# A change to a kernel

A Trainium2 kernel in raw Bass. Each change is traced through the code before it is run; then its result is given, and at the end why.

## The inputs

From the reference program:

~~~python
D_MODEL = 1024
BATCH = 1
SEQ = 256
DEPTH = 2
CHUNK = 64
Q_BLOCK = 128
D_FF = 2816
C_CONV = 512
CONV_WIDTH = 31
N_HEADS = 8
NOPE_DIM = 64
ROPE_DIM = 32
QK_DIM = NOPE_DIM + ROPE_DIM
V_DIM = 64
Q_LORA = 256
KV_LORA = 256
ROPE_THETA = 10000.0
EPS = 1e-6
D_IN = 2 * C_CONV + Q_LORA + KV_LORA + ROPE_DIM + 2 * D_MODEL
kernel_name = 'hybrid_conformer_mla_gated'
_drawn_inputs = setup_inputs
def setup_inputs(seed: int = 0) -> dict:
    key = jax.random.key(seed)
    ks = jax.random.split(key, 32)
    def nrm(k, shape, fan_in):
        return jax.random.normal(k, shape, jnp.float32) * fan_in ** -0.5
    def gain(k, shape):
        return 1.0 + 0.05 * jax.random.normal(k, shape, jnp.float32)
    def small(k, shape, s):
        return s * jax.random.normal(k, shape, jnp.float32)
    x = jax.random.normal(ks[0], (BATCH, SEQ, D_MODEL), jnp.float32)
    offset = jax.random.randint(ks[1], (BATCH, 1), 0, 1024, dtype=jnp.int32)
    positions = offset + jnp.arange(SEQ, dtype=jnp.int32)[None, :]
    return {
        'x': x,
        'positions': positions,
        'ffn1_norm': gain(ks[2], (DEPTH, D_MODEL)),
        'ffn1_w_gate': nrm(ks[3], (DEPTH, D_MODEL, D_FF), D_MODEL),
        'ffn1_w_up': nrm(ks[4], (DEPTH, D_MODEL, D_FF), D_MODEL),
        'ffn1_w_down': nrm(ks[5], (DEPTH, D_FF, D_MODEL), D_FF),
        'mix_norm': gain(ks[6], (DEPTH, D_MODEL)),
        'w_in': nrm(ks[7], (DEPTH, D_MODEL, D_IN), D_MODEL),
        'gate_bias': small(ks[8], (DEPTH, 2, D_MODEL), 0.1),
        'conv_w': nrm(ks[9], (DEPTH, CONV_WIDTH, C_CONV), CONV_WIDTH),
        'conv_b': small(ks[10], (DEPTH, C_CONV), 0.02),
        'conv_ln_g': gain(ks[11], (DEPTH, C_CONV)),
        'conv_ln_b': small(ks[12], (DEPTH, C_CONV), 0.02),
        'w_conv_out': nrm(ks[13], (DEPTH, C_CONV, D_MODEL), C_CONV),
        'cq_norm': gain(ks[14], (DEPTH, Q_LORA)),
        'ckv_norm': gain(ks[15], (DEPTH, KV_LORA)),
        'w_uq': nrm(ks[16], (DEPTH, Q_LORA, N_HEADS * QK_DIM), Q_LORA),
        'w_ukv': nrm(ks[17], (DEPTH, KV_LORA, N_HEADS * (NOPE_DIM + V_DIM)), KV_LORA),
        'q_norm': gain(ks[18], (DEPTH, QK_DIM)),
        'k_norm': gain(ks[19], (DEPTH, QK_DIM)),
        'w_mla_out': nrm(ks[20], (DEPTH, N_HEADS * V_DIM, D_MODEL), N_HEADS * V_DIM),
        'w_out': nrm(ks[21], (DEPTH, D_MODEL, D_MODEL), D_MODEL),
        'ffn2_norm': gain(ks[22], (DEPTH, D_MODEL)),
        'ffn2_w_gate': nrm(ks[23], (DEPTH, D_MODEL, D_FF), D_MODEL),
        'ffn2_w_up': nrm(ks[24], (DEPTH, D_MODEL, D_FF), D_MODEL),
        'ffn2_w_down': nrm(ks[25], (DEPTH, D_FF, D_MODEL), D_FF),
    }
def setup_inputs(seed=0):
    import zlib
    import numpy as np
    out = dict(_drawn_inputs(seed))
    spreads = {}
    factors = {'gate_bias': 3.198,
     'conv_b': 2.993,
     'conv_ln_b': 6.404,
     'cq_norm': 8.0,
     'ckv_norm': 7.192,
     'q_norm': 8.0,
     'k_norm': 8.0}
    for name, (base, spread) in spreads.items():
        noise = np.random.default_rng([zlib.crc32(name.encode()), seed]).standard_normal(out[name].shape)
        drawn = base * np.exp(spread * noise) if base else spread * noise
        out[name] = __import__('jax').numpy.asarray(drawn.astype(out[name].dtype))
    for name, factor in factors.items():
        out[name] = (out[name] * factor).astype(out[name].dtype)
    return out
~~~

## The kernel

This version passes the check below. Parts that the changes do not touch are left out, as marked.

~~~python
from contextlib import ExitStack
import numpy as np
import concourse.bass as bass
from concourse import mybir
ALU = mybir.AluOpType
ACT = mybir.ActivationFunctionType
AX = mybir.AxisListType
F32 = mybir.dt.float32
F32R = mybir.dt.float32r
BF16 = mybir.dt.bfloat16
I32 = mybir.dt.int32
P = 128
DEPTH = 2
D = 1024
SEQ = 256
TT = SEQ // P
KD = D // P
F = 2816
FC = 256
NCH = F // FC
C = 512
CT = C // P
W = 31
H = 8
NOPE, ROPE, VD = 64, 32, 64
QK = NOPE + ROPE
# ... lines 27 to 35 left out
UNIT = 4 * PR
RAW = 3
RING = 6
LEAD = 5
U_FFN = 3 * NCH
U_MIX = 24
U_LAYER = 2 * U_FFN + U_MIX
UB = (0, U_FFN + U_MIX)
UM = U_FFN
# ... lines 45 to 56 left out
V_LG = V_CB + CT
V_LB = V_LG + CT
V_CQ = V_LB + CT
V_CKV = V_CQ + 2
V_QK = V_CKV + 2
V_N = V_QK + 2
def unit_gu(f, c, h):
    if isinstance(c, int) and c == 0:
        return UB[f] + h
    return (c - 1) * 3 + (UB[f] + 2 + h)
def unit_down(f, c):
    if isinstance(c, int) and c == NCH - 1:
        return UB[f] + U_FFN - 1
    return c * 3 + (UB[f] + 4)
# ... lines 71 to 76 left out
def trunk(nc, a):
    with ExitStack() as ctx:
        def sb(name, shape, dt=F32):
            return ctx.enter_context(nc.sbuf_tensor(name, shape, dt))
        def sem(name):
            return ctx.enter_context(nc.semaphore(name))
        raw = sb("raw", [P, RAW, UNIT])
        whi = sb("whi", [P, RING, UNIT], F32R)
        wlo = sb("wlo", [P, RING, UNIT], F32R)
        x = sb("x", [P, TT, D])
        hThi = sb("hThi", [P, KD, SEQ], F32R)
        hTlo = sb("hTlo", [P, KD, SEQ], F32R)
        gThi = sb("gThi", [P, 4, SEQ], F32R)
        gTlo = sb("gTlo", [P, 4, SEQ], F32R)
        htok = sb("htok", [P, TT * D])
        gain = sb("gain", [P, D])
# ... lines 93 to 96 left out
        cacc = sb("cacc", [P, CT, SEQ])
        qkT = sb("qkT", [P, 2, 2 * SEQ])
        pT = sb("pT", [P, 2, 3 * P])
        bias = sb("bias", [P, C])
        mask = sb("mask", [P, SEQ])
        ident = sb("ident", [P, P])
# ... lines 103 to 108 stand in the diff
        small = sb("small", [P, 96 + TT * ROPE])
        expo = sb("expo", [P, 1])
        zero = sb("zero", [P, C], BF16)
        ss = small[:, 0:2]
        ms = small[:, 2:4]
        rs = small[:, 4:6]
# ... lines 115 to 123 left out
        sgate = gates[:, 0, 0:TT * FC].rearrange("p (t f) -> p t f", t=TT)
        gu = gates[:, 1, 0:TT * FC].rearrange("p (t f) -> p t f", t=TT)
        pr = gates[:, :, 2 * D - PR:2 * D]
        junk = gates[:, :, 0:H * QK]
        qtok = htok[:, 0:TT * H * QK].rearrange("p (t h d) -> p t h d", t=TT, h=H)
        otok = gain[:, :].rearrange("p (t n) -> p t n", t=TT)
        diag = qkT[:, 0, 0:SEQ].rearrange("p (t n) -> p t n", t=TT)
        tail = htok[:, TT * H * QK:TT * D]
# ... lines 132 to 137 stand in the diff
        wlo_ready = sem("wlo_ready")
        unit_free = sem("unit_free")
# ... lines 140 to 145 stand in the diff
        const_ready = sem("const_ready")
        dve_const = sem("dve_const")
        rope_step = sem("rope_step")
        trig_ready = sem("trig_ready")
        x_new = sem("x_new")
        sq_ready = sem("sq_ready")
        ms_ready = sem("ms_ready")
        rs_ready = sem("rs_ready")
        h_ready = sem("h_ready")
        ntr = sem("ntr")
        nhi = sem("nhi")
        nlo = sem("nlo")
        gu_done = sem("gu_done")
        silu_ready = sem("silu_ready")
        gu_ready = sem("gu_ready")
        gtr = sem("gtr")
        ghi = sem("ghi")
        glo = sem("glo")
# ... lines 164 to 223 left out
        stored = sem("stored")
        wg = (a["ffn1_w_gate"], a["ffn2_w_gate"])
        wu = (a["ffn1_w_up"], a["ffn2_w_up"])
        wd = (a["ffn1_w_down"], a["ffn2_w_down"])
        norms = (a["ffn1_norm"], a["mix_norm"], a["ffn2_norm"])
        def unit_waits(eng, l, u):
            eng.wait_ge(wlo_ready, l * U_LAYER + u + (RAW + 1))
        def unit_released(eng, l, u):
            eng.wait_ge(unit_free, l * U_LAYER + u + (RING + 1))
        def per_ffn(l, f, c, t):
            return l * (4 * NCH) + c * TT + (2 * NCH * f + t + 1)
        def per_norm(l, n, t):
            return l * (3 * TT) + (n * TT + t + 1)
        def per_norm_half(l, n, t, h):
            return l * (6 * TT) + ((n * TT + t) * 2 + h + 1)
        def slot(u, n):
            return u % n
        def view(t, u0, n, k):
            return t[:, slot(u0, RING), 0:n].rearrange("p (k n) -> p k n", k=k)
        def q_pieces(t):
            if t == 0:
# ... lines 245 to 255 stand in the diff
            def place(l, u, u0, pairs):
                sp.wait_ge(wlo_ready, l * U_LAYER + u + 1)
                for dst, src in pairs:
                    sp.dma_start(dst, src).then_inc(raw_landed[slot(u0, RAW)], 16)
            def gate_up(l, f, c, c0, h):
                u0 = unit_gu(f, c0, h)
                dst = raw[:, slot(u0, RAW), 0:2048].rearrange("p (k g n) -> p k g n", k=4, g=2)
                rows = slice(4 * h * P, 4 * (h + 1) * P)
                cols = bass.ds(c * FC, FC)
                place(l, unit_gu(f, c, h), u0, [
                    (dst[:, :, g, :], w[l, rows, cols].rearrange("(k p) n -> p k n", p=P))
                    for g, w in enumerate((wg[f], wu[f]))])
            def down(l, f, c, c0):
                u0 = unit_down(f, c0)
# ... lines 270 to 284 stand in the diff
                    down(l, f, c - 1, c0 - 1)
                def last():
                    for c in (NCH - 2, NCH - 1):
                        pair(c, c)
                    down(l, f, NCH - 1, NCH - 1)
                chunks(sp, f, first, pair, last)
            def block_of(l, u, w, r0, k, c0, n):
                dst = raw[:, slot(u, RAW), 0:k * n].rearrange("p (k n) -> p k n", k=k)
                src = w[l, r0:r0 + k * P, c0:c0 + n].rearrange("(k p) n -> p k n", p=P)
                h = k // 2
                place(l, u, u, [(dst[:, h:k], src[:, h:k]), (dst[:, 0:h], src[:, 0:h])])
# ... lines 296 to 302 stand in the diff
                    sp.dma_start(qkg[:, n, :], w[bass.ds(l, 1), NOPE:QK].to_broadcast([P, ROPE])).then_inc(vec_landed, 16)
                for h in range(2):
                    block_of(l, UM + M_PR + h, a["w_in"], 4 * h * P, 4, O1, PR)
# ... lines 306 to 315 left out
                for h in range(2):
                    block_of(l, UM + M_MLA + h, a["w_mla_out"], 2 * h * P, 2, 0, D)
                for h in range(2):
                    block_of(l, UM + M_CO + h, a["w_conv_out"], 2 * h * P, 2, 0, D)
# ... lines 320 to 330 stand in the diff
            nc.gpsimd.memset(expo[:, :], -0.5).then_inc(const_ready, 1)
            nc.gpsimd.memset(mean_of[:, :], 1.0 / C).then_inc(const_ready, 1)
            pool.wait_ge(const_ready, 3)
            nc.gpsimd.affine_select(out=ident[:, :], in_=ident[:, :], compare_op=ALU.not_equal, fill=1.0,
# ... lines 335 to 337 left out
            def norm(l, n):
                for t in range(TT):
                    pool.wait_ge(ms_ready, per_norm(l, n, t))
                    root(rs[:, t:t + 1], ms[:, t:t + 1]).then_inc(rs_ready, 1)
            for l in range(DEPTH):
# ... lines 343 to 423 left out
                unit_waits(pool, l, POOL_FIRST - 1)
                for u in range(POOL_FIRST, POOL_LAST + 1):
                    n = USED[u]
                    pool.wait_ge(whi_ready, l * U_LAYER + u + 1)
                    nc.gpsimd.tensor_tensor(wlo[:, slot(u, RING), 0:n], raw[:, slot(u, RAW), 0:n],
                                            whi[:, slot(u, RING), 0:n].bitcast(F32),
                                            ALU.subtract).then_inc(wlo_ready, 1)
                pool.wait_ge(lnv_ready, l + 1)
                root(rs, ms).then_inc(lnr_ready, 1)
                norm(l, 2)
        @block.tensor
        def _(pe):
            def products(out, lhs, rhs, start, stop, skip=False):
                (lh, ll), (rh, rl) = lhs, rhs
                nc.tensor.matmul(out, lh, rh, start=start, stop=False, skip_group_check=skip)
                nc.tensor.matmul(out, lh, rl, start=False, stop=False, skip_group_check=skip)
                return nc.tensor.matmul(out, ll, rh, start=False, stop=stop, skip_group_check=skip)
            def keep_busy(n):
                for _ in range(n):
                    nc.tensor.matmul(bank[:, 4, :], zero[:, 0:P], zero[:, :], start=True, stop=True)
            def hT(k, t=None):
                s = slice(0, SEQ) if t is None else slice(t * P, (t + 1) * P)
                return hThi[:, k, s], hTlo[:, k, s]
            def gT(k, t):
                return gThi[:, k, t * P:(t + 1) * P], gTlo[:, k, t * P:(t + 1) * P]
# ... lines 449 to 477 stand in the diff
                        if t == 1:
# ... lines 479 to 484 stand in the diff
                        pe.wait_ge(nlo, per_norm_half(l, n, 1, 1))
                    else:
                        pe.wait_ge(glo, per_ffn(l, f, c - 1, t))
                    for k in range(2):
                        ins = nc.tensor.transpose(bank[:, 6 + t, k * P:(k + 1) * P], gu[:, t, k * P:(k + 1) * P],
                                                  ident[:, :])
                    ins.then_inc(gtr, 1)
                def down(c, c0, t, last=False):
# ... lines 493 to 517 stand in the diff
                    gate_up(c, c0, 1)
                    down(c - 1, c0 - 1, 0)
# ... lines 520 to 526 stand in the diff
                    gate_up(c, c, 1)
                    turn(c, 0)
                    down(c - 1, c - 1, 0)
# ... lines 530 to 537 stand in the diff
                    for k in range(2):
                        for t in range(TT):
                            o = (k * TT + t) * P
                            ins = nc.tensor.transpose(bank[:, 6 + j, o:o + P],
                                                      pr[:, t, (2 * j + k) * P:(2 * j + k + 1) * P], ident[:, :])
                    ins.then_inc(lat_tr, 1)
            def conv_in(l, j, base, b0, between=None):
                for g in range(2):
                    u = UM + base + g
                    unit_waits(pe, l, u)
# ... lines 548 to 554 left out
                    ins.then_inc(unit_free, 1)
# ... lines 556 to 576 left out
            def head_probs(l, h):
# ... lines 578 to 582 left out
                nc.tensor.transpose(bank[:, 6, 2 * P:3 * P], prob[:, 1, P:2 * P], ident[:, :]).then_inc(pt_done, 1)
# ... lines 584 to 617 left out
            def mixer(l):
# ... lines 619 to 730 left out
                rows_out(l, UM + M_WO, 4, hT, 0, 4, acc_done, between={3: lambda: y_turn(1)})
                pe.wait_ge(yt_lo, l * 4 + 4)
                rows_out(l, UM + M_WO, 4, hT, 1, 2, acc_done, between={3: lambda: norm(l, 2, 0)})
# ... lines 734 to 740 stand in the diff
                ffn(l, 1)
        @block.scalar
        def _(act):
            def split(l, u0, turns=0):
                n = (l * (U_LAYER // RAW) + turns + (u0 // RAW + 1)) * 32
                act.wait_ge(raw_landed[slot(u0, RAW)], n)
                act.wait_ge(unit_free, l * U_LAYER + turns * RAW + (u0 + 1))
                nc.scalar.activation(whi[:, slot(u0, RING), 0:USED[u0]], raw[:, slot(u0, RAW), 0:USED[u0]],
# ... lines 749 to 758 stand in the diff
                    nc.scalar.activation(hThi[:, 4 * h:4 * h + 4, t * P:(t + 1) * P],
                                         bank[:, 6 + h, :].rearrange("p (k n) -> p k n", k=4),
                                         ACT.Copy).then_inc(nhi, 1)
            def ffn(l, f):
                def silu(c, t):
                    if t == 0:
# ... lines 765 to 771 stand in the diff
                        unit_released(act, l, c * 3 + (UB[f] - 2))
                    nc.scalar.activation(gThi[:, (c0 % 2) * 2:(c0 % 2) * 2 + 2, t * P:(t + 1) * P],
                                         bank[:, 6 + t, 0:2 * P].rearrange("p (k n) -> p k n", k=2),
                                         ACT.Copy).then_inc(ghi, 1)
                def first():
# ... lines 777 to 782 left out
                def pair(c, c0, i=0):
                    u = UB[f] + 2 + 3 * c0
                    split(l, u, i)
                    silu(c, 0)
                    round_gu(c - 1, c0 - 1, 1)
                    split(l, u + 1, i)
                    silu(c, 1)
                    round_gu(c, c0, 0)
                    split(l, u + 2, i)
# ... lines 792 to 810 left out
            def mixer(l):
# ... lines 812 to 814 left out
                def load_bias(g):
                    act.dma_start(bias[:, :], a["gate_bias"][l, g // 2:g // 2 + 1, (g % 2) * C:(g % 2 + 1) * C]
                                  .to_broadcast([P, C])).then_inc(bias_landed, 16)
# ... lines 818 to 836 left out
                for j in range(2):
                    act.wait_ge(lat_tr, l * 2 + j + 1)
                    for k in range(2):
                        nc.scalar.activation(gThi[:, 2 * j + k, :], bank[:, 6 + j, k * SEQ:(k + 1) * SEQ], ACT.Copy,
                                             scale=vec[:, V_CQ + 2 * j + k:V_CQ + 2 * j + k + 1]).then_inc(lat_hi, 1)
                one()
                unit_released(act, l, UM + M_C01 + 1)
                nc.scalar.activation(cacc[:, 0:2, :].rearrange("p c n -> p (c n)"), bank[:, 5, :], ACT.Tanh,
                                     scale=0.5).then_inc(tanh_ready, 1)
# ... lines 846 to 883 left out
                nc.scalar.activation(cacc[:, 2:4, :].rearrange("p c n -> p (c n)"), bank[:, 1, :], ACT.Tanh,
                                     scale=0.5).then_inc(tanh_ready, 1)
                one()
                one()
                def head_copy(h):
                    act.wait_ge(qkt_done, l * H + h + 1)
                    for j in range(2):
                        nc.scalar.activation(qkT[0:QK, h % 2, j * SEQ:(j + 1) * SEQ],
                                             bank[0:QK, 4, j * SEQ:(j + 1) * SEQ], ACT.Copy,
                                             scale=vec[0:QK, V_QK + j:V_QK + j + 1]).then_inc(qkt_ready, 1)
# ... lines 894 to 899 left out
                def head_probs(h):
                    act.wait_ge(pt_done, l * H + h + 1)
                    nc.scalar.activation(pT[:, h % 2, :], bank[:, 6, 0:3 * P], ACT.Copy).then_inc(pt_ready, 1)
                def gate_tanh(g):
                    for t in range(TT):
                        act.wait_ge(gate_sum, l * 8 + (g * 2 + t + 1))
                        o = gates[:, t, g * C:(g + 1) * C]
                        nc.scalar.activation(o, o, ACT.Tanh, scale=0.5).then_inc(gate_ready, 1)
# ... lines 908 to 925 left out
                nc.scalar.activation(csq, cacc[:, :, :], ACT.Square).then_inc(csq_ready, 1)
                for t in range(TT):
                    act.wait_ge(ot_done, l * 2 + t + 1)
                    nc.scalar.activation(hThi[:, 0:4, t * P:(t + 1) * P],
                                         bank[:, 4 + t, :].rearrange("p (k n) -> p k n", k=4),
# ... lines 931 to 937 stand in the diff
                    nc.scalar.activation(cacc[:, ct, :], cacc[:, ct, :], ACT.Silu,
                                         scale=vec[:, V_LG + ct:V_LG + ct + 1],
                                         bias=vec[:, V_LB + ct:V_LB + ct + 1]).then_inc(act_silu, 1)
                act.wait_ge(act_silu, (l + 1) * CT)
                nc.scalar.activation(gThi[:, :, :], cacc[:, :, :], ACT.Copy).then_inc(c_hi, 1)
                one()
                one()
                for t in range(TT):
                    for h in range(2):
                        act.wait_ge(yt_done, l * 4 + t * 2 + h + 1)
                        nc.scalar.activation(hThi[:, 4 * h:4 * h + 4, t * P:(t + 1) * P],
                                             bank[:, 2 * t + h, :].rearrange("p (k n) -> p k n", k=4),
                                             ACT.Copy).then_inc(yt_hi, 1)
                    if t == 0:
# ... lines 952 to 976 stand in the diff
                dve.wait_ge(whi_ready, l * U_LAYER + turns * RAW + (u0 + 1))
                n = USED[u0]
                nc.vector.tensor_tensor(wlo[:, slot(u0, RING), 0:n], raw[:, slot(u0, RAW), 0:n],
                                        whi[:, slot(u0, RING), 0:n].bitcast(F32),
                                        ALU.subtract).then_inc(wlo_ready, 1)
            def rest(out, in_, hi):
                return nc.vector.tensor_tensor(out, in_, hi.bitcast(F32), ALU.subtract)
            def norm_scale(l, n, t):
                dve.wait_ge(sq_ready, per_norm(l, n, t))
                nc.vector.tensor_scalar(ms[:, t:t + 1], ss[:, t:t + 1], 1.0 / D, EPS, ALU.mult,
                                        ALU.add).then_inc(ms_ready, 1)
# ... lines 988 to 994 stand in the diff
            def norm_rest(l, n, t):
                for h in range(2):
                    dve.wait_ge(nhi, per_norm_half(l, n, t, h))
# ... lines 998 to 1003 stand in the diff
                else:
                    unit_released(dve, l, u_last)
                nc.vector.scalar_tensor_tensor(out=x[:, t, :], in0=bank[:, b0:b0 + 2, :].rearrange("p b n -> p (b n)"),
                                               scalar=0.5, in1=x[:, t, :], op0=ALU.mult,
                                               op1=ALU.add).then_inc(x_new, 1)
            def ffn(l, f):
                def mul(c, t):
# ... lines 1011 to 1018 stand in the diff
                    rest(gTlo[:, (c0 % 2) * 2:(c0 % 2) * 2 + 2, t * P:(t + 1) * P],
                         bank[:, 6 + t, 0:2 * P].rearrange("p (k n) -> p k n", k=2), o).then_inc(glo, 1)
                def pair(c, c0, i=0):
                    u = UB[f] + 2 + 3 * c0
                    split(l, u, i)
                    mul(c, 0)
                    rest_gu(c - 1, c0 - 1, 1)
                    split(l, u + 1, i)
                    mul(c, 1)
                    rest_gu(c, c0, 0)
                    split(l, u + 2, i)
                split(l, UB[f] + 2)
                mul(0, 0)
                split(l, UB[f] + 3)
                mul(0, 1)
                rest_gu(0, 0, 0)
                split(l, UB[f] + 4)
                with dve.Fori(0, (NCH - 3) // 2) as i:
                    pair(i * 2 + 1, 1, i * 2)
                    pair(i * 2 + 2, 2, i * 2)
                pair(NCH - 2, NCH - 2)
                c = NCH - 1
                if f == 0:
                    split(l, UB[f] + 2 + 3 * c)
                else:
                    split(l, UB[f] + U_FFN - 1)
                mul(c, 0)
                rest_gu(c - 1, c - 1, 1)
                if f == 0:
                    split(l, UB[f] + 3 + 3 * c)
                mul(c, 1)
                rest_gu(c, c, 0)
                if f == 0:
                    split(l, UB[f] + 4 + 3 * c)
                rest_gu(c, c, 1)
            def mixer(l):
# ... lines 1055 to 1140 left out
                def head_max(h):
# ... lines 1142 to 1147 left out
                    nc.vector.tensor_tensor_reduce(out=prob[:, 0, 0:P], in0=bank[:, 5, 0:P], in1=mask[:, P:2 * P],
                                                   scale=neg_qscale[:, h:h + 1], scalar=3e38, op0=ALU.add,
                                                   op1=ALU.min, accum_out=neg_max[:, 0:1]).then_inc(max_ready, 1)
                    nc.vector.tensor_tensor_reduce(out=prob[:, 1, :], in0=bank[:, 5, P:3 * P], in1=mask[:, :],
                                                   scale=neg_qscale[:, H + h:H + h + 1], scalar=3e38, op0=ALU.add,
# ... lines 1153 to 1205 left out
                for t in range(TT):
                    nc.vector.tensor_scalar(diag[:, t, :], ident[:, :], rs[:, t:t + 1], float(C), ALU.mult,
                                            ALU.mult).then_inc(diag_ready, 1)
                dve.wait_ge(lnb_done, l + 1)
                nc.vector.tensor_tensor(cacc[:, :, :], cacc[:, :, :],
                                        bank[:, 6:7, 0:SEQ].to_broadcast([P, CT, SEQ]),
                                        ALU.mult).then_inc(ln_ready, 1)
                unit_waits(dve, l, POOL_LAST)
# ... lines 1214 to 1218 left out
                rest(gTlo[:, :, :], cacc[:, :, :], gThi[:, :, :]).then_inc(c_lo, 1)
# ... lines 1220 to 1224 left out
                for t in range(TT):
# ... lines 1226 to 1232 left out
                    for h in range(2):
                        o = gates[:, t, h * C:(h + 1) * C]
                        nc.vector.tensor_tensor(o, o, gates[:, t, D + h * C:D + (h + 1) * C],
                                                ALU.add).then_inc(y_ready, 1)
                    for h in range(2):
                        dve.wait_ge(yt_hi, l * 4 + t * 2 + h + 1)
                        rest(hTlo[:, 4 * h:4 * h + 4, t * P:(t + 1) * P],
                             bank[:, 2 * t + h, :].rearrange("p (k n) -> p k n", k=4),
                             hThi[:, 4 * h:4 * h + 4, t * P:(t + 1) * P]).then_inc(yt_lo, 1)
# ... lines 1242 to 1245 left out
            nc.vector.memset(zero[:, :], 0.0).then_inc(dve_const, 1)
            nc.vector.memset(mask[:, :], 0.0).then_inc(dve_const, 1)
            nc.vector.memset(cu[:, :, 0:W - 1], 0.0)
            dve.wait_ge(dve_const, 2)
# ... lines 1250 to 1283 stand in the diff
def kernel(**inputs):
    import concourse.bacc as bacc
    from concourse.bass_utils import run_bass_kernel_spmd
# ... lines 1287 to 1303 left out
~~~

## The check

Each version is built for the chip and then run in the instruction-level simulator with its race detector on. The run must end, and the outputs must be finite and agree with the reference within bounds. A version can fail by a data race, a semaphore race, a deadlock, NaN or inf, wrong values, a read of memory that it has not written, or a refusal by the build. The simulator fills memory that was never written with NaN and refuses most reads of bytes that still belong to an earlier tile.

## Change 1, to the kernel above

~~~diff
--- before.py
+++ after.py
@@ -103,6 +103,7 @@
         mean_of = sb("mean_of", [P, P])
         vec = sb("vec", [P, V_N])
         qkg = sb("qkg", [P, 2, ROPE])
+        fgain = sb("fgain", [P, DEPTH, 2, KD])
         posi = sb("posi", [P, TT], I32)
         ang = sb("ang", [P, 4, TT, HALF])
         cossin = sb("cossin", [P, 2, TT, HALF])
@@ -132,6 +133,7 @@
         rot = tail.rearrange("p (j t h d) -> p j t h d", j=2, t=TT, h=H)
         prob = tail.rearrange("p (t k) -> p t k", t=TT)
         csq = cu[:, :, W - 1:W - 1 + SEQ]
+        gain_rows = cacc[0:2 * DEPTH * KD, 0, 0:P]
         bank = ctx.enter_context(nc.psum_tensor("bank", [P, 8, 512], F32))
         raw_landed = [sem(f"raw_landed{i}") for i in range(RAW)]
         whi_ready = sem("whi_ready")
@@ -140,6 +142,14 @@
         small_landed = sem("small_landed")
         x_landed = [sem(f"x_landed{t}") for t in range(TT)]
         gain_landed = sem("gain_landed")
+        fgain_landed = sem("fgain_landed")
+        fgain_turned = sem("fgain_turned")
+        fgain_ready = sem("fgain_ready")
+        first_landed = sem("first_landed")
+        first_hi = sem("first_hi")
+        first_lo = sem("first_lo")
+        last_half = sem("last_half")
+        last_new = sem("last_new")
         bias_landed = sem("bias_landed")
         vec_landed = sem("vec_landed")
         vec_used = sem("vec_used")
@@ -245,11 +255,11 @@
                 return (bank[:, 0, :], 0, 512), (bank[:, 1, 0:256], 512, H * QK)
             return (bank[:, 1, 256:512], 0, 256), (bank[:, 2, :], 256, H * QK)
         block = ctx.enter_context(nc.Block())
-        def chunks(eng, f, first, pair, last):
+        def chunks(eng, f, first, pair, last, c0=1):
             first()
             with eng.Fori(0, (NCH - 3) // 2) as i:
-                pair(i * 2 + 1, 1)
-                pair(i * 2 + 2, 2)
+                pair(i * 2 + c0, c0)
+                pair(i * 2 + c0 + 1, c0 + 1)
             last()
         @block.sync
         def _(sp):
@@ -270,15 +280,26 @@
                 dst = raw[:, slot(u0, RAW), 0:2048].rearrange("p (k n) -> p k n", k=2)
                 place(l, unit_down(f, c), u0, [
                     (dst[:, k, :], wd[f][l, bass.ds(c * FC + k * P, P), :]) for k in range(2)])
-            def load_gain(l, n):
-                sp.wait_ge(h_ready, l * (3 * TT) + (n * TT + 1))
-                sp.dma_start(gain[:, :], norms[n][bass.ds(l, 1), :].to_broadcast([P, D])).then_inc(gain_landed, 16)
+            def first_units(h):
+                u0 = unit_gu(0, 0, h)
+                dst = raw[:, slot(u0, RAW), 0:2048].rearrange("p (k g n) -> p k g n", k=4, g=2)
+                sp.wait_ge(wlo_ready, u0 + 1)
+                for q, landed in enumerate((first_landed, raw_landed[slot(u0, RAW)])):
+                    rows = slice((4 * h + 2 * q) * P, (4 * h + 2 * q + 2) * P)
+                    for g, w in enumerate((wg[0], wu[0])):
+                        sp.dma_start(dst[:, 2 * q:2 * q + 2, g, :],
+                                     w[0, rows, 0:FC].rearrange("(k p) n -> p k n", p=P)).then_inc(landed, 16)
+            def load_gain(l):
+                sp.dma_start(gain[:, :], norms[1][bass.ds(l, 1), :].to_broadcast([P, D])).then_inc(gain_landed, 16)
             def ffn(l, f):
                 def first():
-                    gate_up(l, f, 0, 0, 0)
-                    if f == 0:
-                        load_gain(l, 0)
-                    gate_up(l, f, 0, 0, 1)
+                    if l == 0 and f == 0:
+                        first_units(0)
+                        first_units(1)
+                        sp.dma_start(x[:, 1, :], a["x"][0, P:SEQ, :]).then_inc(x_landed[1], 16)
+                    else:
+                        gate_up(l, f, 0, 0, 0)
+                        gate_up(l, f, 0, 0, 1)
                 def pair(c, c0):
                     gate_up(l, f, c, c0, 0)
                     gate_up(l, f, c, c0, 1)
@@ -296,7 +317,7 @@
             sp.dma_start(x[:, 0, :], a["x"][0, 0:P, :]).then_inc(x_landed[0], 16)
             for l in range(DEPTH):
                 ffn(l, 0)
-                load_gain(l, 1)
+                load_gain(l)
                 sp.wait_ge(vec_used, l + 1)
                 sp.dma_start(vec[:, :], a["vec"][l]).then_inc(vec_landed, 16)
                 for n, w in enumerate((a["q_norm"], a["k_norm"])):
@@ -320,11 +341,13 @@
                 for h in range(4):
                     block_of(l, UM + M_WO + h, a["w_out"], 2 * h * P, 2, 0, D)
                 ffn(l, 1)
-            for t in range(TT):
-                sp.wait_ge(x_new, TT + 6 * DEPTH - (TT - 1 - t))
-                sp.dma_start(a["out"][0, t * P:(t + 1) * P, :], x[:, t, :]).then_inc(stored, 16)
-            sp.wait_ge(gain_landed, 16 * 3 * DEPTH)
-            sp.wait_ge(stored, 16 * TT)
+            sp.wait_ge(x_new, 6 * DEPTH + 1)
+            sp.dma_start(a["out"][0, 0:P, :], x[:, 0, :]).then_inc(stored, 16)
+            for h in range(2):
+                sp.wait_ge(last_new, h + 1)
+                sp.dma_start(a["out"][0, P:SEQ, h * 512:(h + 1) * 512], x[:, 1, h * 512:(h + 1) * 512]).then_inc(stored, 16)
+            sp.wait_ge(gain_landed, 16 * DEPTH)
+            sp.wait_ge(stored, 16 * 3)
         @block.gpsimd
         def _(pool):
             nc.gpsimd.memset(ident[:, :], 0.0).then_inc(const_ready, 1)
@@ -449,29 +472,36 @@
             def wt(u0, n, k, row, cols):
                 return view(whi, u0, n, k)[:, row, cols], view(wlo, u0, n, k)[:, row, cols]
             def norm(l, n, t):
-                if n == 0 and t == 0:
-                    keep_busy(12)
-                pe.wait_ge(h_ready, l * (3 * TT) + (n * TT + t + 2))
+                if n == 1:
+                    pe.wait_ge(h_ready, l * TT + t + 1)
+                else:
+                    pe.wait_ge(x_new, l * 6 + (n * TT + t + 1))
+                    if l == 0 and n == 0:
+                        pe.wait_ge(x_landed[t], 16)
                 for h in range(2):
                     if t:
                         pe.wait_ge(nlo, per_norm_half(l, n, 0, h))
                     for k in range(4):
-                        o = t * D + (4 * h + k) * P
-                        ins = nc.tensor.transpose(bank[:, 6 + h, k * P:(k + 1) * P], htok[:, o:o + P], ident[:, :])
+                        o = (4 * h + k) * P
+                        rows = htok[:, t * D + o:t * D + o + P] if n == 1 else x[:, t, o:o + P]
+                        ins = nc.tensor.transpose(bank[:, 6 + h, k * P:(k + 1) * P], rows, ident[:, :])
                     ins.then_inc(ntr, 1)
-                if n == 0 and t == 0:
-                    keep_busy(5)
             def ffn(l, f):
                 n = 2 * f
-                def gate_up(c, c0, t):
+                def gate_up(c, c0, t, between=None):
                     if not isinstance(c, int) or c > 0:
                         pe.wait_ge(gu_ready, per_ffn(l, f, c - 1, t))
                     for h in range(2):
                         if isinstance(c, int) and c == 0:
                             pe.wait_ge(nlo, per_norm_half(l, n, t, h))
-                        if t == 0:
+                        startup = isinstance(c, int) and (l, f, c, t) == (0, 0, 0, 0)
+                        if startup:
+                            pe.wait_ge(first_lo, h + 1)
+                        elif t == 0:
                             unit_waits(pe, l, unit_gu(f, c, h))
                         for k in range(4):
+                            if startup and k == 2:
+                                unit_waits(pe, l, unit_gu(f, c, h))
                             ins = products(bank[:, 4 + t, :], hT(4 * h + k, t),
                                            wt(unit_gu(f, c0, h), 2048, 4, k, slice(0, 2 * FC)),
                                            start=(h == 0 and k == 0), stop=(h == 1 and k == 3))
@@ -479,6 +509,8 @@
                             ins.then_inc(unit_free, 1)
                         elif h == 1:
                             ins.then_inc(gu_done, 1)
+                        if between and h == 0:
+                            between()
                 def turn(c, t):
                     pe.wait_ge(gu_ready, per_ffn(l, f, c, t))
                     if isinstance(c, int) and c == 0:
@@ -493,25 +525,31 @@
                     pe.wait_ge(glo, per_ffn(l, f, c, t))
                     if t == 0:
                         unit_waits(pe, l, unit_down(f, c))
-                    for k in range(2):
-                        for m in range(2):
-                            ins = products(bank[:, 2 * t + m, :], gT((c0 % 2) * 2 + k, t),
-                                           wt(unit_down(f, c0), 2048, 2, k, slice(m * 512, (m + 1) * 512)),
-                                           start=False, stop=last and k == 1, skip=True)
+                    final = last and (l, f, t) == (DEPTH - 1, 1, 1)
+                    order = [(k, m) for m in range(2) for k in range(2)] if final else [
+                        (k, m) for k in range(2) for m in range(2)]
+                    for k, m in order:
+                        ins = products(bank[:, 2 * t + m, :], gT((c0 % 2) * 2 + k, t),
+                                       wt(unit_down(f, c0), 2048, 2, k, slice(m * 512, (m + 1) * 512)),
+                                       start=(isinstance(c, int) and c == 0 and k == 0),
+                                       stop=last and k == 1, skip=True)
+                        if final and (k, m) == (1, 0):
+                            ins.then_inc(last_half, 1)
                     if t == 1:
                         ins.then_inc(unit_free, 1)
                     elif last:
                         ins.then_inc(acc_done, 1)
                 def first():
-                    if f == 0:
+                    if l == 0 and f == 0:
                         norm(l, n, 0)
-                    gate_up(0, 0, 0)
-                    norm(l, n, 1)
-                    for b in range(4):
-                        nc.tensor.matmul(bank[:, b, :], zero[:, 0:P], zero[:, :], start=True, stop=False,
-                                         skip_group_check=True)
+                        keep_busy(3)
+                        gate_up(0, 0, 0)
+                        norm(l, n, 1)
+                    else:
+                        gate_up(0, 0, 0, between=lambda: norm(l, n, 1))
                     gate_up(0, 0, 1)
                     turn(0, 0)
+                    pair(1, 1)
                 def pair(c, c0):
                     gate_up(c, c0, 0)
                     turn(c - 1, 1)
@@ -520,7 +558,6 @@
                     turn(c, 0)
                     down(c - 1, c0 - 1, 1)
                 def last():
-                    pair(NCH - 2, NCH - 2)
                     c = NCH - 1
                     gate_up(c, c, 0)
                     turn(c - 1, 1)
@@ -530,8 +567,11 @@
                     turn(c, 1)
                     down(c, c, 0, last=True)
                     down(c - 1, c - 1, 1)
+                    if f == 1 and l + 1 < DEPTH:
+                        pe.wait_ge(glo, per_ffn(l, f, c, 1))
+                        norm(l + 1, 0, 0)
                     down(c, c, 1, last=True)
-                chunks(pe, f, first, pair, last)
+                chunks(pe, f, first, pair, last, c0=2)
             def latents_turn(l):
                 for j in range(2):
                     pe.wait_ge(pr_norm, l + 1)
@@ -734,7 +774,11 @@
             pe.sem_inc(unit_free, RING)
             pe.wait_ge(const_ready, 4)
             pe.wait_ge(dve_const, 1)
-            keep_busy(10)
+            keep_busy(6)
+            pe.wait_ge(fgain_landed, 16 * 2 * DEPTH)
+            nc.tensor.transpose(bank[:, 0, 0:2 * DEPTH * KD], gain_rows, ident[0:2 * DEPTH * KD, 0:2 * DEPTH * KD]
+                                ).then_inc(fgain_turned, 1)
+            keep_busy(4)
             for l in range(DEPTH):
                 ffn(l, 0)
                 mixer(l)
@@ -749,10 +793,31 @@
                                      ACT.Copy).then_inc(whi_ready, 1)
             def norm_squares(l, n, t):
                 act.wait_ge(x_new, l * 6 + (n * TT + t + 1))
-                if n == 0:
+                if l == 0 and n == 0:
                     act.wait_ge(x_landed[t], 16)
                 nc.scalar.activation(htok[:, t * D:(t + 1) * D], x[:, t, :], ACT.Square,
                                      accum_out=ss[:, t:t + 1]).then_inc(sq_ready, 1)
+            def first_split(u, q):
+                if q == 0:
+                    act.wait_ge(first_landed, 32 * (u + 1))
+                else:
+                    act.wait_ge(raw_landed[slot(u, RAW)], 32)
+                act.wait_ge(unit_free, u + 1)
+                cols = slice(q * 1024, (q + 1) * 1024)
+                nc.scalar.activation(whi[:, slot(u, RING), cols], raw[:, slot(u, RAW), cols],
+                                     ACT.Copy).then_inc(whi_ready if q else first_hi, 1)
+            def gained_round(l, n, t, h):
+                act.wait_ge(ntr, per_norm_half(l, n, t, h))
+                act.wait_ge(fgain_ready, 1)
+                for k in range(4 * h, 4 * h + 4):
+                    ins = nc.scalar.activation(hThi[:, k, t * P:(t + 1) * P],
+                                               bank[:, 6 + h, (k - 4 * h) * P:(k - 4 * h + 1) * P], ACT.Copy,
+                                               scale=fgain[:, l, n // 2, k:k + 1])
+                ins.then_inc(nhi, 1)
+            def ffn_norm(l, n, t):
+                for h in range(2):
+                    gained_round(l, n, t, h)
+                norm_squares(l, n, t)
             def norm_round(l, n, t):
                 for h in range(2):
                     act.wait_ge(ntr, per_norm_half(l, n, t, h))
@@ -765,7 +830,10 @@
                         act.wait_ge(gu_done, l * (2 * NCH) + c + (NCH * f + 1))
                     else:
                         unit_released(act, l, unit_gu(f, c, 1))
-                    nc.scalar.activation(sgate[:, t, :], bank[:, 4 + t, 0:FC], ACT.Silu).then_inc(silu_ready, 1)
+                    if isinstance(c, int) and c == 0:
+                        act.wait_ge(rs_ready, per_norm(l, 2 * f, t))
+                    nc.scalar.activation(sgate[:, t, :], bank[:, 4 + t, 0:FC], ACT.Silu,
+                                         scale=rs[:, t:t + 1]).then_inc(silu_ready, 1)
                 def round_gu(c, c0, t):
                     act.wait_ge(gtr, per_ffn(l, f, c, t))
                     if not (isinstance(c, int) and c == 0):
@@ -931,7 +999,6 @@
                                          ACT.Copy).then_inc(ot_hi, 1)
                 gate_tanh(3)
                 one()
-                act.dma_start(gain[:, :], norms[2][bass.ds(l, 1), :].to_broadcast([P, D])).then_inc(gain_landed, 16)
                 load_tables(ACT.Silu, 89)
                 act.wait_ge(ln_ready, l + 1)
                 for ct in range(CT):
@@ -952,25 +1019,38 @@
                         one()
                         one()
                 assert next(s) == UB[1] + 2
+            for l in range(DEPTH):
+                for f in range(2):
+                    act.dma_start(gain_rows[(2 * l + f) * KD:(2 * l + f + 1) * KD, :],
+                                  norms[2 * f][l].rearrange("(k p) -> k p", p=P)).then_inc(fgain_landed, 16)
             for t in range(TT):
                 act.dma_start(posi[:, t:t + 1], a["positions"][0, t * P:(t + 1) * P].unsqueeze(1)
                               ).then_inc(small_landed, 16)
-            act.wait_ge(x_landed[0], 16)
-            act.dma_start(x[:, 1, :], a["x"][0, P:SEQ, :]).then_inc(x_landed[1], 16)
+            act.wait_ge(fgain_turned, 1)
+            nc.scalar.activation(fgain.rearrange("p l f k -> p (l f k)"), bank[:, 0, 0:2 * DEPTH * KD],
+                                 ACT.Copy).then_inc(fgain_ready, 1)
             for l in range(DEPTH):
-                for n, (stage, lead) in enumerate(((lambda: ffn(l, 0), 0), (lambda: mixer(l), UM),
-                                                   (lambda: ffn(l, 1), UB[1]))):
-                    for t in range(TT):
-                        norm_squares(l, n, t)
-                        if n == 0 and t == 0:
-                            split(l, 0)
-                        norm_round(l, n, t)
-                        if n == 0 and t == 0:
-                            split(l, 1)
-                    if n == 1:
-                        for u in range(lead + 2, lead + LEAD):
-                            split(l, u)
-                    stage()
+                if l == 0:
+                    for h in range(2):
+                        gained_round(0, 0, 0, h)
+                        for q in range(2):
+                            first_split(h, q)
+                    norm_squares(0, 0, 0)
+                else:
+                    split(l, 0)
+                    ffn_norm(l, 0, 0)
+                    split(l, 1)
+                ffn_norm(l, 0, 1)
+                ffn(l, 0)
+                for t in range(TT):
+                    norm_squares(l, 1, t)
+                    norm_round(l, 1, t)
+                for u in range(UM + 2, UM + LEAD):
+                    split(l, u)
+                mixer(l)
+                for t in range(TT):
+                    ffn_norm(l, 2, t)
+                ffn(l, 1)
         @block.vector
         def _(dve):
             def split(l, u0, turns=0):
@@ -988,7 +1068,7 @@
             def norm_apply(l, n, t):
                 dve.wait_ge(rs_ready, per_norm(l, n, t))
                 if t == 0:
-                    dve.wait_ge(gain_landed, l * 48 + 16 * (n + 1))
+                    dve.wait_ge(gain_landed, l * 16 + 16)
                 nc.vector.scalar_tensor_tensor(out=htok[:, t * D:(t + 1) * D], in0=x[:, t, :],
                                                scalar=rs[:, t:t + 1], in1=gain[:, :], op0=ALU.mult,
                                                op1=ALU.mult).then_inc(h_ready, 1)
@@ -998,6 +1078,25 @@
                     rest(hTlo[:, 4 * h:4 * h + 4, t * P:(t + 1) * P],
                          bank[:, 6 + h, :].rearrange("p (k n) -> p k n", k=4),
                          hThi[:, 4 * h:4 * h + 4, t * P:(t + 1) * P]).then_inc(nlo, 1)
+            def first_split(u, q):
+                if q == 0:
+                    dve.wait_ge(first_hi, u + 1)
+                else:
+                    dve.wait_ge(whi_ready, u + 1)
+                cols = slice(q * 1024, (q + 1) * 1024)
+                nc.vector.tensor_tensor(wlo[:, slot(u, RING), cols], raw[:, slot(u, RAW), cols],
+                                        whi[:, slot(u, RING), cols].bitcast(F32),
+                                        ALU.subtract).then_inc(wlo_ready if q else first_lo, 1)
+            def gained_rest(l, n, t, h):
+                dve.wait_ge(nhi, per_norm_half(l, n, t, h))
+                dve.wait_ge(fgain_ready, 1)
+                for k in range(4 * h, 4 * h + 4):
+                    ins = nc.vector.scalar_tensor_tensor(out=hTlo[:, k, t * P:(t + 1) * P],
+                                                         in0=bank[:, 6 + h, (k - 4 * h) * P:(k - 4 * h + 1) * P],
+                                                         scalar=fgain[:, l, n // 2, k:k + 1],
+                                                         in1=hThi[:, k, t * P:(t + 1) * P].bitcast(F32),
+                                                         op0=ALU.mult, op1=ALU.subtract)
+                ins.then_inc(nlo, 1)
             def residual(l, stage, t, b0, u_last):
                 if t == 0:
                     dve.wait_ge(acc_done, l * 3 + stage + 1)
@@ -1011,8 +1110,11 @@
                     dve.wait_ge(silu_ready, per_ffn(l, f, c, t))
                     if not (isinstance(c, int) and c == 0):
                         dve.wait_ge(gtr, per_ffn(l, f, c - 1, t))
-                    nc.vector.tensor_tensor(gu[:, t, :], sgate[:, t, :], bank[:, 4 + t, FC:2 * FC],
-                                            ALU.mult).then_inc(gu_ready, 1)
+                    if isinstance(c, int) and c == 0:
+                        dve.wait_ge(rs_ready, per_norm(l, 2 * f, t))
+                    nc.vector.scalar_tensor_tensor(out=gu[:, t, :], in0=bank[:, 4 + t, FC:2 * FC],
+                                                   scalar=rs[:, t:t + 1], in1=sgate[:, t, :], op0=ALU.mult,
+                                                   op1=ALU.mult).then_inc(gu_ready, 1)
                 def rest_gu(c, c0, t):
                     dve.wait_ge(ghi, per_ffn(l, f, c, t))
                     o = gThi[:, (c0 % 2) * 2:(c0 % 2) * 2 + 2, t * P:(t + 1) * P]
@@ -1250,34 +1352,50 @@
             nc.vector.memset(mask[0:CHUNK, P + CHUNK:2 * P], MASKED)
             dve.sem_inc(wlo_ready, RAW)
             dve.sem_inc(vec_used, 1)
-            dve.sem_inc(h_ready, 1)
             dve.sem_inc(x_new, TT)
             for l in range(DEPTH):
-                def norm(n, t):
-                    norm_scale(l, n, t)
-                    norm_apply(l, n, t)
-                    norm_rest(l, n, t)
-                for t in range(TT):
-                    norm_scale(l, 0, t)
-                    norm_apply(l, 0, t)
-                    if t == 0:
-                        split(l, 0)
-                    norm_rest(l, 0, t)
-                    if t == 0:
-                        split(l, 1)
+                def rest_of(n, t):
+                    for h in range(2):
+                        gained_rest(l, n, t, h)
+                if l == 0:
+                    for h in range(2):
+                        gained_rest(0, 0, 0, h)
+                        for q in range(2):
+                            first_split(h, q)
+                    norm_scale(0, 0, 0)
+                else:
+                    split(l, 0)
+                    rest_of(0, 0)
+                    residual(l - 1, 2, 1, 2, UB[1] + U_FFN - 1)
+                    norm_scale(l, 0, 0)
+                    split(l, 1)
+                rest_of(0, 1)
+                norm_scale(l, 0, 1)
                 ffn(l, 0)
                 for t in range(TT):
                     residual(l, 0, t, 2 * t, UB[0] + U_FFN - 1)
-                    norm(1, t)
+                    norm_scale(l, 1, t)
+                    norm_apply(l, 1, t)
+                    norm_rest(l, 1, t)
                 for u in range(UM + 2, UM + LEAD):
                     split(l, u)
                 mixer(l)
-                for t in range(TT):
-                    residual(l, 1, t, 4 - 2 * t, UM + U_MIX - 1)
-                    norm(2, t)
+                residual(l, 1, 0, 4, UM + U_MIX - 1)
+                rest_of(2, 0)
+                residual(l, 1, 1, 2, UM + U_MIX - 1)
+                norm_scale(l, 2, 0)
+                rest_of(2, 1)
+                norm_scale(l, 2, 1)
                 ffn(l, 1)
-                for t in range(TT):
-                    residual(l, 2, t, 2 * t, UB[1] + U_FFN - 1)
+                residual(l, 2, 0, 0, UB[1] + U_FFN - 1)
+            for h in range(2):
+                if h == 0:
+                    dve.wait_ge(last_half, 1)
+                else:
+                    unit_released(dve, DEPTH - 1, UB[1] + U_FFN - 1)
+                o = x[:, 1, h * 512:(h + 1) * 512]
+                nc.vector.scalar_tensor_tensor(out=o, in0=bank[:, 2 + h, :], scalar=0.5, in1=o, op0=ALU.mult,
+                                               op1=ALU.add).then_inc(last_new, 1)
 _BIG = ["x", "positions", "ffn1_norm", "ffn1_w_gate", "ffn1_w_up", "ffn1_w_down", "mix_norm", "w_in", "gate_bias",
         "w_conv_out", "w_uq", "w_ukv", "q_norm", "k_norm", "w_mla_out", "w_out", "ffn2_norm", "ffn2_w_gate",
         "ffn2_w_up", "ffn2_w_down"]
~~~

### Trace

1. The diff, in order.
- `fgain` [P,2,2,8] fp32 is new (128 bytes per partition).
- `gain_rows` aliases `cacc` on partitions 0..31. Eight semaphores are new.
- `chunks` takes `c0`.
- SP: `first_units` loads weight units 0 and 1 in halves on `first_landed` and `raw_landed`. `load_gain` shrinks to one load per layer. The last store is split.
- PE: `norm` transposes `x` for n = 0, 2. `gate_up` gets a startup path and `between`. `down` uses `start` instead of zero matmuls, with a reordered final call. `pair(1, 1)` moves to `first`.
- PE preamble: transposes `gain_rows` into bank 0.
- ACT: `first_split`, `gained_round`, `ffn_norm`, and `silu` scaled by `rs`. The `norms[2]` load goes.
- DVE: `first_split`, `gained_rest`, `mul` scaled by `rs`, residuals reordered, last residual in halves.

2. Gain table. Four DMAs write 8 rows each, 4 × 16 = 64 on `fgain_landed`, and PE waits `16 * 2 * DEPTH` = 64, which only all four can meet. Row (2l+f)·8+k holds gain k·128..k·128+127, so after the transpose column (l,f,k) matches `fgain[:, l, n // 2, k:k + 1]`. `ident` is ready by `const_ready, 4`. ACT copies bank 0 and raises `fgain_ready`; both `gained_round` and `gained_rest` wait on it. PE next writes bank 0 in `down(0, 0, 0)`, behind `glo`, which follows ACT's later work. This closes.

3. Algebra. The transposed `x` times gain feeds the matmul, and `rs` then multiplies the gate inside Silu and the up half in `mul`. As `rs` is per token on partitions, the result equals the earlier norm. Both readers wait `rs_ready` at c = 0, and `rs` changes only after a later `norm_scale`, which DVE runs after every `mul`. Values hold.

4. Counts. `x_new` starts at 2. Layer 0 residuals bring it to 4, 6 and 8, with n=2, t=0 waiting 5 and layer 1's n=0 waiting 7 and 8. The final t=0 residual gives 13 = `6 * DEPTH + 1`. `h_ready` now rises twice per layer, matching `l * TT + t + 1`. `gain_landed` is 16 per layer, matching `l * 16 + 16`.

5. Does the layer crossing deadlock? PE's tail of ffn(0,1) issues `down(c, c, 0, last=True)`, then waits `glo` and x_new 7, which is `residual(0, 2, 0)` after `acc_done`. DVE reaches it after `rest_gu(c, c, 1)`. DVE's layer 1 then does `split(l, 0)`, `rest_of(0, 0)` and `residual(l - 1, 2, 1, ...)`. ACT's `split(1, 0)` needs unit_free U_LAYER+1, that is, unit U_LAYER−6 released, long before the tail. PE's `norm(1, 0, 0)` is issued before the last `down`, so `residual` t=1 gets its release afterwards. PE `between` waits x_new 8, supplied by that residual. There is no cycle.

6. Banks 6 and 7 in that crossing: `turn` results are read by ACT and then DVE, and `glo` for (c,1) covers both. `hThi` columns overwritten by `gained_round` were last read by `gate_up` matmuls ahead of the transposes on PE, and the Trainium skill's TensorE page says matmuls complete in program order. It closes.

7. Loops. PE `Fori` with c0=2 covers chunks 2..9 in four trips, `pair(1, 1)` is static, and `last` handles 10. `start` is true only for integer c = 0, k = 0, so each of banks 0..3 is opened once per stage. The final order (0,0),(1,0),(0,1),(1,1) raises `last_half` at (1,0), when bank 2 is done; DVE reads bank 2 while PE writes bank 3. Fine.

8. `load_gain` lost its wait. At l=1 the DMA overwrites `gain`, also `otok`. SP has by then passed `wlo_ready` waits late in ffn(1,0), and DVE raises those only after the previous mixer. At l=0 nothing earlier uses `gain` in the printed lines. Left-out mixer lines are not judged.

9. First units. SP runs
 `for q, landed in enumerate((first_landed, raw_landed[slot(u0, RAW)]))` with two DMAs (g = 0, 1) per q, each `.then_inc(landed, 16)`. For h=0: first_landed +32, raw_landed[0] +32. For h=1: first_landed +32, raw_landed[1] +32. ACT waits `first_landed, 32 * (u + 1)`: 32 for unit 0, 64 for unit 1.
 Can the value 32 be reached by unit 1's increments before unit 0's two DMAs have landed?

10. What separates the two units on SP is `sp.wait_ge(wlo_ready, u0 + 1)`: 1 for unit 0 and 2 for unit 1. DVE's preamble does `dve.sem_inc(wlo_ready, RAW)`, giving 3 at once. So both waits pass without any weight being processed, and all eight weight DMAs are issued back to back. Nothing makes the second unit's `first_landed` DMAs wait until ACT has seen 32.

11. Do the DMAs finish in issue order, which would save it? The Trainium skill's DMA page says completion is not FIFO per issuing engine, and that two in-flight DMAs sharing a semaphore can let an earlier wait pass through the later one's engine increments. Four DMAs share `first_landed`; a mix such as 12 + 10 + 6 + 4 also makes 32. Then ACT's `first_split(0, 0)` reads `raw[:, 0, 0:1024]` while part is still in flight.

12. Does another wait guard that read? `first_split` q=0 has only `first_landed` and `unit_free, u + 1`; the latter comes from PE's `sem_inc(unit_free, RING)`. The preceding `gained_round` waits `ntr` and `fgain_ready`, which depend on `x_landed[0]` and the gain DMAs, not on the weights. It stays open. The wait of 64 for unit 1 is sound, since it is the total, and the raw_landed waits of 32 are per slot and use both of a slot's DMAs.

13. Remaining DMA counts that the change touches: `stored` is awaited at 48, its total; `x_landed` is separate per t; `gain_landed`'s second load is separated by a layer. None repeats the fault.

14. Forecast. The order, counts, banks and arithmetic hold in the printed lines. The one fault is the wait `first_landed >= 32`, which increments of unit 0 and of unit 1 can both meet. It stands at the very start of the run, whatever the actual timing, so a semaphore race should be reported first. The unfinished bytes of `raw` would be its data-side consequence.

Verdict before the run: it fails with a semaphore race (chance of passing: 6 in 100).

### Result

The version failed with a semaphore race.

~~~text
SemaphoreRace: Activation (I-5143) waits for semaphore $113 first_landed >= 32, which can be met by SP (I-54) (incremented it to 16), SP (I-55) (incremented it to 32) and also by SP (I-59) (incremented it to 48), SP (I-60) (incremented it to 64): on hardware the wait may pass after either.
~~~

## Trying a fix

Steps 9 to 11 found it: I-54 and I-55 are unit 0's `first_landed` loads (16, 32), and I-59 and I-60 are unit 1's (48, 64). Either pair can meet ACT's wait for 32. Each unit needs its own semaphore.

~~~diff
--- before.py
+++ after.py
@@ -146,5 +146,5 @@
         fgain_turned = sem("fgain_turned")
         fgain_ready = sem("fgain_ready")
-        first_landed = sem("first_landed")
+        first_landed = [sem(f"first_landed{h}") for h in range(2)]
         first_hi = sem("first_hi")
         first_lo = sem("first_lo")
@@ -285,5 +285,5 @@
                 dst = raw[:, slot(u0, RAW), 0:2048].rearrange("p (k g n) -> p k g n", k=4, g=2)
                 sp.wait_ge(wlo_ready, u0 + 1)
-                for q, landed in enumerate((first_landed, raw_landed[slot(u0, RAW)])):
+                for q, landed in enumerate((first_landed[h], raw_landed[slot(u0, RAW)])):
                     rows = slice((4 * h + 2 * q) * P, (4 * h + 2 * q + 2) * P)
                     for g, w in enumerate((wg[0], wu[0])):
@@ -800,5 +800,5 @@
             def first_split(u, q):
                 if q == 0:
-                    act.wait_ge(first_landed, 32 * (u + 1))
+                    act.wait_ge(first_landed[u], 32)
                 else:
                     act.wait_ge(raw_landed[slot(u, RAW)], 32)
~~~

Each `first_landed[h]` receives exactly two increments of 16, and ACT waits for their total, 32, so no other unit's load can meet the wait. The `raw_landed` counts stay as they were. The patch adds one semaphore and no new wait, so it brings no deadlock. The remaining risk is a second fault that the first hid, in the reordered layer crossing or against left-out mixer lines. Chance of passing: 83 in 100.

The patched version passed the check.

The run confirms that one semaphore per unit clears the report and that no further fault in the change trips the check; the patched version was not run on a chip. The patch cures the fault: each wait of 32 is now its semaphore's total. It gives up no overlap and no part of the change, at the price of one semaphore. A separate semaphore is not the only cure: a wait for 64 at unit 0 as well would count all four loads, but it would hold unit 0's first split until unit 1's loads have landed.

## Why change 1 failed

The deciding rule is in the Trainium skill's DMA page: completion is not FIFO per issuing engine, and two DMAs in flight on one semaphore can fill an earlier wait's count. Before the change each unit's loads went to `raw_landed[slot(u0, RAW)]`, and `place` let the next load on that slot start only after `wlo_ready` showed the earlier unit consumed.

A chip would be exposed too: `first_split(0, 0)` could read `raw` bytes not yet landed, a hazard that page reports observed on trn2. This kernel on a chip: not run.

The trace in hindsight. The trace's forecast was right. Steps 9 to 12 decided it: totals of 32 and 64, the preamble's 3 on `wlo_ready`, and no other guard on the read.

Step 8 holds in "DVE raises those only after the previous mixer": at l = 1 SP's waits late in ffn(1,0) need `wlo_ready` counts that DVE raises inside ffn(1,0) itself, which comes after that mixer.

The patched version's pass settles that steps 2 to 8 hide no further fault the check reports. Step 8 left the mixer's use of `otok` open, since those lines are left out.

To carry over. When a change puts DMAs of two successive loads on one semaphore, and a wait counts only the earlier load, check that something orders the later load after that wait, or after the increments that it counts; a wait already satisfied by a preamble increment does neither. A wait for the total of all the loads needs no such order.
